# A change to a kernel

A Trainium2 kernel in raw Bass. Each change is traced through the code before it is run; then its result is given, and at the end why.

## The inputs

From the reference program:

~~~python
D_MODEL = 1024
BATCH = 1
SEQ = 256
DEPTH = 2
SSD_EXPAND = 2
SSD_INNER = SSD_EXPAND * D_MODEL
SSD_HEAD_DIM = 64
SSD_HEADS = SSD_INNER // SSD_HEAD_DIM
SSD_GROUPS = 4
SSD_STATE = 128
SSD_CONV = 5
SSD_CHUNK = 128
SSD_CONV_CH = SSD_INNER + 2 * SSD_GROUPS * SSD_STATE
DIFF_HEAD_DIM = 64
DIFF_HEADS = D_MODEL // (2 * DIFF_HEAD_DIM)
DIFF_WIDTH = DIFF_HEADS * 2 * DIFF_HEAD_DIM
Q_BLOCK = 128
ROPE_THETA = 10000.0
MEM_TOKENS = 256
CROSS_HEADS = 4
CROSS_HEAD_DIM = D_MODEL // CROSS_HEADS
CROSS_WIDTH = CROSS_HEADS * CROSS_HEAD_DIM
N_BRANCH = 3
IN_COLS = (SSD_INNER + SSD_CONV_CH + 2 * SSD_HEADS + 4 * DIFF_WIDTH
           + 2 * CROSS_WIDTH + N_BRANCH * D_MODEL)
DEEPNORM_ALPHA = (2 * DEPTH) ** 0.25
DEEPNORM_BETA = (8 * DEPTH) ** -0.25
NORM_EPS = 1e-5
N_META = 16
CONV_GROUPS = 8
CONV_GROUP_DIM = 64
D_CONV = CONV_GROUPS * CONV_GROUP_DIM
CONV_WIDTH = 3
MLA_HEADS = 8
QK_NOPE = 64
QK_ROPE = 32
V_HEAD = 64
Q_LORA = 256
KV_LORA = 128
NEG_INF = -1e30
def setup_inputs(seed=0):
    out = dict(first_inputs(seed))
    for name, value in second_inputs(seed + 1).items():
        if name != "x":
            out[name + "_2"] = value
    return out
def setup_inputs(seed=0):
    import zlib
    import numpy as np
    out = dict(_drawn_inputs(seed))
    spreads = {}
    factors = {'mem': 6.403,
     'conv_b': 8.0,
     'd_skip': 8.0,
     'ssd_norm_w': 8.0,
     'diff_lam': 8.0,
     'diff_norm_w': 8.0,
     'w_mem_kv': 6.037,
     'w_br_cross': 6.103,
     'gate_b': 8.0,
     'ln_g': 3.697,
     'ln_b': 3.611,
     'mix_b_gate_2': 8.0,
     'q_norm_g_2': 8.0,
     'kv_norm_g_2': 8.0}
    for name, (base, spread) in spreads.items():
        noise = np.random.default_rng([zlib.crc32(name.encode()), seed]).standard_normal(out[name].shape)
        drawn = base * np.exp(spread * noise) if base else spread * noise
        out[name] = __import__('jax').numpy.asarray(drawn.astype(out[name].dtype))
    for name, factor in factors.items():
        out[name] = (out[name] * factor).astype(out[name].dtype)
    return out
~~~

## The kernel

This version passes the check below. Parts that the changes do not touch are left out, as marked.

~~~python
import math
from contextlib import ExitStack
import concourse.bass as bass
from concourse import mybir
import numpy as np
F32 = mybir.dt.float32
F32R = mybir.dt.float32r
I32 = mybir.dt.int32
ACT = mybir.ActivationFunctionType
ALU = mybir.AluOpType
AXX = mybir.AxisListType.X
ds = bass.ds
P = 128
D = 1024
KT = D // P
DEPTH = 2
SEQ = 256
META = 16
TOK2 = META + SEQ
TOK_TILES = [(0, 128), (128, 128), (256, 16)]
SSD_INNER, SSD_HEADS, GROUPS, HEADS_PER_GROUP = 2048, 32, 4, 8
# ... lines 22 to 27 left out
CQ0 = DQ0 + 4 * D
CG0 = CQ0 + D
GL0 = CG0 + D
# ... lines 31 to 37 stand in the diff
D_FF = 2816
FT = D_FF // P
CONV2 = 512
# ... lines 41 to 45 left out
PB_CONVB, PB_NORM, PB_GATE, PB_LNG, PB_LNB, PB_DNW = 0, 24, 40, 64, 72, 80
PB_ROWS = 81
PA_ROWS = CONV_TAPS * CONV_TILES
PC_LNG, PC_LNB, PC_GATE, PC_CONV, PC_QN, PC_KVN = 0, 24, 48, 64, 76, 78
PC_ROWS = 79
K_ID = 0
K_MU = K_ID + P
K_ML = K_MU + 2 * P
K_ONES = K_ML + 2 * P
K_MEAN = K_ONES + P
K_ROT = K_MEAN + P
# ... lines 57 to 64 left out
K_COLS = K_SUB + P
PARAM_LOADS = 1 + DEPTH * 18
RAW = 2
PARTS = 4
UNIT_INC = 32
LO_CREDIT = 3
SETUP_H = 15
L1_Q, L1_H = 42, 80
A_Q, B_Q, C_Q, D_Q = 0, 16, 32, 40
A_H, B_H, C_H, D_H = 0, 32, 64, 76
BASE2_Q, BASE2_H = DEPTH * L1_Q, SETUP_H + DEPTH * L1_H
L2_Q, L2_H = 46, 92
DN_Q = 11
M1_Q, M3_Q, M4_Q, M5_Q, F2_Q = 17, 21, 25, 27, 29
M1_H, M3_H, M4_H, M5_H, F2_H = 26, 34, 54, 62, 66
# ... lines 80 to 121 left out
def build(nc, a):
    ctx = ExitStack()
    with ctx:
# ... lines 125 to 134 left out
        const = sb("const", [P, K_COLS])
        xT = sb("xT", [P, KT, TOK2])
# ... lines 137 to 160 left out
        ps = [ctx.enter_context(nc.psum_tensor(f"ps{i}", [P, 512], F32)) for i in range(8)]
        def view(buf, at, n, w):
            return buf[:, at:at + n * w].rearrange("p (n w) -> p n w", w=w)
        ident = const[:, K_ID:K_ID + P]
# ... lines 165 to 198 left out
        xbc = cut(6, SEQ)
        xbc_t = cut(2, SEQ)
        z_t, z_silu = cut(2, SEQ), cut(4, SEQ)
        xs_tok = cut(2, 512)
# ... lines 203 to 225 left out
        squares = cut(KT, TOK2)
# ... lines 227 to 239 left out
        wr = [sem(f"weights_in{i}") for i in range(RAW)]
        hi_ready = sem("weights_hi_ready")
        lo_ready = sem("weights_lo_ready")
        gd = sem("tile_done")
        gf = [sem(f"bank_free{i}") for i in range(2)]
# ... lines 245 to 256 left out
        S = {n: sem(n) for n in names.split()}
# ... lines 258 to 266 left out
        def _(sp):
            sp.dma_start(const[:, :], a["constants"]).then_inc(tabs_in, 16)
            sp.dma_start(x_tok, a["x"][0].rearrange("(t p) d -> p t d", p=P)).then_inc(inputs_in, 16)
            sp.dma_start(mem_tok, a["mem"][0].rearrange("(t p) d -> p t d", p=P)).then_inc(inputs_in, 16)
            sp.dma_start(meta_tok[0:META, 0, :], a["meta_tokens_2"]).then_inc(inputs_in, 16)
            def unit(Q, u, l, *pieces):
                moves = [(raw[:, u % RAW, k0:k0 + nk, c0:c0 + n], wcols(name, l, wk, nk, c, n)) for k0, nk, c0, n, name, wk, c in pieces]
                sp.wait_ge(lo_ready, 4 * Q + 2 * u + (LO_CREDIT - 2))
                for dst, src in moves:
                    sp.dma_start(dst, src).then_inc(wr[u % RAW], 16)
# ... lines 277 to 281 left out
            with sp.Fori(0, DEPTH) as l:
                L = l * L1_Q
# ... lines 284 to 305 left out
            def feed_forward(l, Q, up, down):
                with sp.Fori(0, FT // 2) as i:
                    for u in range(2):
                        cols(Q + i, u, l, up, u * D_FF + i * 256)
                with sp.Fori(0, 2) as i:
                    for u in range(6):
                        cols(Q + i * 3 + DN_Q, u, l, down, (u // 3) * 256 + i * 512, (u % 3) * 8, DOWN_KT[u % 3])
            with sp.Fori(0, DEPTH) as l:
                L = l * L2_Q + BASE2_Q
                feed_forward(l, L, "ffn1_w_up_2", "ffn1_w_down_2")
# ... lines 316 to 319 left out
                with sp.Fori(0, 4) as i:
# ... lines 321 to 323 left out
                    sp.wait_ge(gd, l * (2 * L2_H) + i * 10 + (2 * (BASE2_H + M3_H) - 4))
                    sp.dma_start(w_uq, wcols("w_uq_2", l, 0, 2, i * (2 * QD), 2 * QD)).then_inc(S["mla_weights"], 16)
                    sp.dma_start(w_ukv, wcols("w_ukv_2", l, 0, 1, i * 256, 256)).then_inc(S["mla_weights"], 16)
                with sp.Fori(0, 2) as i:
                    for u in range(2):
                        c = u * 256 + i * 512
                        unit(L + i + M4_Q, u, l, (0, 4, 0, 2 * P, "w_br_conv_2", 0, c), (4, 4, 0, 2 * P, "w_br_mla_2", 0, c))
# ... lines 331 to 336 stand in the diff
                sp.dma_start(a["out"][0, t * P:(t + 1) * P, :], out_tok[:, t, :]).then_inc(out_done, 16)
            sp.wait_ge(out_done, 32)
        @block.gpsimd
        def _(pool):
            def add_bias(NL, n):
                pool.wait_ge(S["bias_ready"], NL + 1)
                for o in range(KT):
                    pool.wait_ge(S["x_ready"], NL * KT + KT + o + 1)
                    x = xT[:, o, TOK2 - n:TOK2]
# ... lines 346 to 352 left out
        def _(pe):
            mm = pe.matmul
            def bank(T, k):
                pe.wait_ge(gf[k % 2], T + k // 2 + 1)
# ... lines 357 to 362 left out
            def read(T, k):
                pe.wait_ge(gf[k % 2], T + k // 2 + 2)
            def split(Q, p):
                pe.wait_ge(lo_ready, 4 * Q + p + 1 + LO_CREDIT)
# ... lines 367 to 371 left out
            def proj(Q, T, k, p, x, n=SEQ, j0=0, nk=KT, ready=None):
                bank(T, k)
                split(Q, p)
                for j in range(j0, j0 + nk):
                    if ready is not None:
                        pe.wait_ge(S["x_ready"], ready + j + 1)
                    m = passes(ps[k % 2][:, 0:n], p % PARTS, j, x, j, j == j0, j == j0 + nk - 1)
# ... lines 379 to 383 left out
            def mean_part(T, o, n):
                read(T, o)
                m = mm(ps[2][:, 0:n], const[:, K_SUB:K_SUB + P], xT[:, o, TOK2 - n:TOK2], start=(o == 0), stop=(o == SUB - 1))
# ... lines 387 to 403 stand in the diff
            def turn(srcs):
                nonlocal k
                pe.wait_ge(gf[k % 2], k // 2 + 1)
                at = 0
                for s in srcs:
                    r, c = s.shape
                    m = pe.transpose(ps[k % 2][0:c, at:at + r], s, const[0:r, K_ID:K_ID + r])
# ... lines 411 to 420 left out
            for rows_x, n in ((rows_a, PA_ROWS), (rows_b, PB_ROWS), (rows_c, PC_ROWS)):
# ... lines 422 to 425 left out
            with pe.Fori(0, DEPTH) as l:
                L, LH = l * L1_Q, l * L1_H + SETUP_H
# ... lines 428 to 437 left out
                with pe.Fori(0, GROUPS) as g:
                    Q, T, G = L + g * 4 + A_Q, LH + g * 8 + A_H, l * GROUPS + g
# ... lines 440 to 442 left out
                    for p in (2, 3):
                        square_sum(p, G * 4 + p - 1)
                    pe.wait_ge(S["a_staged"], G + 1)
# ... lines 446 to 451 left out
                    mm(ps[7][0:8, P:SEQ], a_group[:, 1, 0, :], tri_le, start=False, stop=True)
                    mm(ps[7][0:8, SEQ:2 * SEQ], a_group[:, 1, 1, :], ml, start=True, stop=False)
# ... lines 454 to 470 stand in the diff
                        sel = const[0:8, K_ID + j:K_ID + j + 1].to_broadcast([8, P])
                        for d in range(2):
                            m = mm(ps[2 + j % 2][:, d * SEQ:(d + 1) * SEQ], sel, cum_row[0:8, d, :], start=True, stop=True)
                        m.then_inc(S["bc_done"], 1)
                    def head(j):
# ... lines 476 to 481 stand in the diff
                        w = decay[:, j % 2, :]
                        mm(out, x[0], w[:, 0:256], start=True, stop=False, skip_group_check=True)
# ... lines 484 to 488 left out
                    for j in range(HEADS_PER_GROUP):
# ... lines 490 to 494 left out
                        if j in (5, 7):
                            square_sum((j - 5) // 2, G * 4 + (j - 5) // 2 + 3)
# ... lines 497 to 579 left out
                with pe.Fori(0, 4) as i:
                    Q, T = L + i * 2 + C_Q, LH + i * 3 + C_H
# ... lines 582 to 595 left out
                pe.wait_ge(S["merged_ready"], l * 4 + 4)
                def project_out(Q, T, NL, x, n):
                    for o in range(KT):
# ... lines 599 to 607 stand in the diff
                    for k in range(4):
                        proj(Q + i, T + i * 2, k, k, x2, TOK2, ready=NL * KT if k == 0 else None)
                pe.wait_ge(S["h_ready"], f * FT + FT)
                for n in range(4):
                    for u in range(3):
                        for o in range(2):
                            if u == 0:
                                bank(T + FT, 2 * n + o)
                            p = 6 * n + 2 * u + o
                            split(Q + DN_Q, p)
                            for j in range(DOWN_KT[u]):
# ... lines 619 to 631 stand in the diff
                Q, T = L + M1_Q, LH + M1_H
                for k in range(6):
                    proj(Q, T, k, k, x2, TOK2, ready=NL * KT + KT if k == 0 else None)
# ... lines 635 to 638 left out
                read(T, 3)
                mm(ps[4][0:QD, 0:TOK2], const[0:QD, K_ROT2:K_ROT2 + QD], kr_raw[0:QD, :], start=True,
# ... lines 641 to 643 left out
                with pe.Fori(0, 4) as i:
                    pe.wait_ge(S["lat_ready"], l + 1)
                    pe.wait_ge(S["kr_ready"], l + 1)
                    Q, T, N = L + i + M3_Q, LH + i * 5 + M3_H, l * 4 + i
# ... lines 648 to 654 left out
                    pe.wait_ge(gf[1], T + 3)
# ... lines 656 to 708 left out
            for k in range(4):
                pe.wait_ge(gf[k % 2], T + k // 2 + 1)
# ... lines 711 to 715 left out
        def _(act):
            def fn(out, in_, f, **kw):
                return act.activation(out, in_, f, **kw)
            def copy(out, in_, scale=1.0):
                return act.activation(out, in_, ACT.Copy, scale=scale)
            def done(T, k):
                act.wait_ge(gd, T * 2 + k + 1)
            def split(Q, p):
                if p % 2 == 0:
                    act.wait_ge(wr[p // 2 % RAW], (Q + p // PARTS + 1) * UNIT_INC)
                copy(w_hi[:, p % PARTS, :, :], raw[:, p // 2 % RAW, :, (p % 2) * P:(p % 2 + 1) * P]).then_inc(hi_ready, 1)
            def split_after(Q, T, k, p):
                done(T, k)
                split(Q, p)
            def first_squares(NL, b_col, params, n):
                copy(norm_bias[:, :], params[:, ds(b_col, KT)]).then_inc(S["bias_ready"], 1)
# ... lines 732 to 744 stand in the diff
                fn(rstd_in[:, 0:n], rstd[:, 0:n], ACT.Sqrt, bias=const[:, K_EPS + eps:K_EPS + eps + 1]).then_inc(S["rstd_ready"], 1)
                for o in range(KT):
                    act.wait_ge(S["ln_scaled"], NL * KT + o + 1)
                    fn(x_hi[:, o, c], xT[:, o, c], ACT.Identity, bias=norm_bias[:, o:o + 1]).then_inc(S["x_hi_ready"], 1)
            taps, pb_, pc_ = [t[:, :, :].rearrange("p l n -> p (l n)") for t in (pa_all, pb_all, pc_all)]
# ... lines 750 to 754 left out
            for l in range(DEPTH):
                load(rows_a[0:PA_ROWS, l, :], a["conv_w"][l].rearrange("k (t p) -> (k t) p", p=P))
                for at, src in ((PB_CONVB, a["conv_b"][l]), (PB_NORM, a["ssd_norm_w"][l]), (PB_LNG, a["ln_g"][l]),
                                (PB_LNB, a["ln_b"][l]), (PB_DNW, a["diff_norm_w"][l])):
# ... lines 759 to 761 left out
                for at, src in ((PC_LNG, a["ln_g_2"][l]), (PC_LNB, a["ln_b_2"][l]), (PC_GATE, a["mix_b_gate_2"][l]),
# ... lines 763 to 774 left out
            for c, n in ((META, SEQ), (0, META)):
                for f in range(KT):
                    done(0, k)
                    copy(xT[:, f, c:c + n], ps[k % 2][:, 0:n]).then_inc(gf[k % 2], 1)
                    k += 1
            for b in range(2):
                act.wait_ge(gf[b], k // 2 + 1)
            for h in range(2):
                copy(x_hi[:, 4 * h:4 * h + 4, :], xT[:, 4 * h:4 * h + 4, :]).then_inc(S["x_hi_ready"], 4)
            for f in range(KT):
                done(0, k)
                copy(mem_hi[:, f, :], ps[k % 2][:, 0:SEQ]).then_inc(S["mem_hi_ready"], 1)
                k += 1
            act.wait_ge(params_in, 16 * PARAM_LOADS)
            fn(neg_a[:, :, :], neg_a[:, :, :], ACT.Exp).then_inc(S["nega_exp"], 1)
            act.wait_ge(S["lam_dot"], 1)
            fn(stats[:, 4:8], stats[:, 0:4], ACT.Exp).then_inc(S["lam_exp"], 1)
            for dst, pieces in ((pa_all, ((0, PA_ROWS, 0.5),)),
                                (pb_all, ((PB_CONVB, PB_NORM, 0.5), (PB_NORM, PB_GATE, 1.0), (PB_GATE, PB_LNG, 0.5), (PB_LNG, PB_ROWS, 1.0))),
                                (pc_all, ((0, PC_GATE, 1.0), (PC_GATE, PC_CONV, 0.5), (PC_CONV, PC_ROWS, 1.0)))):
                for l in range(DEPTH):
                    done(0, k)
                    for lo, hi, s in pieces:
                        m = copy(dst[:, l, lo:hi], ps[k % 2][:, lo:hi], s)
                    m.then_inc(gf[k % 2], 1)
                    k += 1
# ... lines 801 to 810 stand in the diff
                    Q, T, G = L + g * 4 + A_Q, LH + g * 8 + A_H, l * GROUPS + g
                    def conv_tanh(j):
                        act.wait_ge(S["conv_acc"], G * 6 + j + 1)
                        if j >= 2:
                            act.wait_ge(S["conv_ready"], G * 6 + j - 1)
                        fn(xbc_t[:, j % 2, :], xbc[:, j, :], ACT.Tanh).then_inc(S["conv_tanh"], 1)
                    zeros = view(const, K_CAUS2, 6, 2)
                    copy(conv_in[:, :, 0:2], zeros)
                    copy(conv_in[:, :, 2 + SEQ:4 + SEQ], zeros)
                    for j in range(6):
                        done(T, j)
                        copy(conv_in[:, j, 2:2 + SEQ], ps[j % 2][:, 0:SEQ]).then_inc(gf[j % 2], 1)
                        act.drain()
                        first = g * 4 + j if j < 4 else g + 16 + 4 * (j - 4)
                        fn(xbc[:, j, :], conv_in[:, j, 0:SEQ], ACT.Identity, scale=taps[:, ds(l * PA_ROWS + first, 1)],
                           bias=pb_[:, ds(l * PB_ROWS + first + PB_CONVB, 1)]).then_inc(S["first_tap"], 1)
# ... lines 827 to 829 left out
                    def z_tile(j):
                        done(T, 6 + j)
                        copy(z_silu[:, j, :], ps[j % 2][:, 0:SEQ])
                        if j >= 2:
                            act.wait_ge(S["conv_ready"], G * 6 + j + 3)
                        fn((z_t if j < 2 else xbc_t)[:, j % 2, :], ps[j % 2][:, 0:SEQ], ACT.Tanh, scale=0.5).then_inc(gf[j % 2], 1)
                        split(Q, 6 + j + 4)
                    act.wait_ge(S["row_done"], G + 1)
                    copy(cum_group[:, :, :, :].rearrange("p t d h -> p (t d h)"), ps[4][:, 0:32])
                    copy(cum_row[0:8, :, :].rearrange("p d s -> p (d s)"), ps[7][0:8, :]).then_inc(S["row_ready"], 1)
# ... lines 840 to 849 stand in the diff
                        act.wait_ge(S["bc_done"], G * 8 + j + 1)
                        for d, t, to, of in cuts:
                            m = fn(expo[:, j % 2, to], ps[2 + j % 2][:, of], ACT.Relu, scale=-1.0, bias=cum_group[:, t, d, j:j + 1])
                        m.then_inc(S["expo_ready"], 1)
                        act.drain()
                        if j >= 2:
                            act.wait_ge(S["y_done"], G * 8 + j - 1)
                        fn(decay[:, j % 2, :], expo[:, j % 2, :], ACT.Exp, scale=-1.0).then_inc(S["decay_ready"], 1)
                    def gate(j):
                        done(T, 10 + j)
# ... lines 860 to 871 stand in the diff
                            z_tile(3)
# ... lines 873 to 882 stand in the diff
                    Q, T, N = L + i * 4 + B_Q, LH + i * 8 + B_H, l * 4 + i
                    def evac(k, out, scale=1.0):
                        done(T, k)
                        copy(out, ps[k % 2][:, 0:SEQ], scale).then_inc(gf[k % 2], 1)
# ... lines 887 to 914 left out
                    for h in range(2):
                        act.wait_ge(S["mix_turned"], N * 2 + h + 1)
                        copy(p_mixT[h].rearrange("p a b -> p (a b)"), ps[6 + h][:, :]).then_inc(S["mixT_ready"], 1)
                    for e in range(2):
                        done(T, 12 + e)
                        fn(dg[:, e, :], ps[e][:, 0:SEQ], ACT.Tanh, scale=0.5).then_inc(S["dg_tanh"], 1)
# ... lines 921 to 927 left out
                    fn(cg_t[:, 0, :], ps[0][:, 0:SEQ], ACT.Tanh, scale=0.5).then_inc(S["cg_tanh"], 1)
                    split(Q, 18)
                    act.wait_ge(S["pv_done"], N + 1)
                    fn(o_sq, ps[2][:, :], ACT.Square).then_inc(S["o_squared"], 1)
                    done(T, 15)
                    fn(cg_t[:, 1, :], ps[1][:, 0:SEQ], ACT.Tanh, scale=0.5).then_inc(S["cg_tanh"], 1)
                    split(Q, 19)
                    act.wait_ge(S["cturned"], N + 1)
                    copy(pcT.rearrange("p a b -> p (a b)"), ps[5][:, :]).then_inc(S["cT_ready"], 1)
                    act.wait_ge(S["o_var"], N + 1)
                    fn(o_rs, o_rs2, ACT.Sqrt).then_inc(S["o_rsq"], 1)
                act.wait_ge(S["ssd_ready"], l + 1)
                for c in range(8):
# ... lines 941 to 943 left out
                    copy(y_hi[:, 4 * c:4 * c + 4, :], y_all[:, 4 * c:4 * c + 4, :]).then_inc(S["y_hi_ready"], 1)
                with act.Fori(0, 4) as i:
                    Q, T = L + i * 2 + C_Q, LH + i * 3 + C_H
                    for p, k in ((4, 0), (5, 1), (6, 0), (7, 1), (8, 2), (9, 3), (10, 4), (11, 5)):
# ... lines 948 to 958 stand in the diff
                        fn(ff_t[:, j, :], ps[j][:, 0:TOK2], ACT.Tanh, scale=0.5).then_inc(S["ff_tanh"], 1)
                        split(Q + i, j + 4)
                    for j in range(2):
# ... lines 962 to 984 stand in the diff
                    copy(out, ps[k % 2][0:m, 0:TOK2], scale).then_inc(gf[k % 2], 1)
                for k in range(3):
                    evac(T, k, lat_raw[:, k, :])
                    split(Q, k + 4)
                act.drain()
                fn(lat_sq, lat_raw, ACT.Square).then_inc(S["lat_squared"], 1)
# ... lines 991 to 996 left out
                fn(lat_rs[:, 0:2, :], lat_rs[:, 0:2, :], ACT.Sqrt).then_inc(S["lrs_ready"], 1)
# ... lines 998 to 1003 left out
                copy(y2_hi[:, 0:4, :], y_conv).then_inc(S["conv2_hi"], 1)
                with act.Fori(0, 4) as i:
                    Q, T, N = L + i + M3_Q, LH + i * 5 + M3_H, l * 4 + i
                    def gate(j):
                        done(T, 6 + j)
                        fn(gate2[:, ds(i * 4 + j, 1), :].rearrange("p a s -> p (a s)"), ps[j % 2][:, 0:TOK2], ACT.Tanh, scale=0.5,
                           bias=pc_[:, ds(row + i * 4 + (PC_GATE + j), 1)]).then_inc(gf[j % 2], 1)
# ... lines 1011 to 1016 left out
                    copy(v2_tok[:, 0, :], ps[0][:, 0:2 * VH]).then_inc(gf[0], 1)
                    done(T, 5)
                    copy(v2_tok[:, 1, :], ps[1][:, 0:2 * VH])
                    copy(v2_tok[0:META, 2, :], ps[1][0:META, 2 * VH:4 * VH]).then_inc(gf[1], 1)
                    gate(0)
                    gate(1)
                    for h in range(2):
# ... lines 1024 to 1027 left out
                        fn(p_h2[0:META, h, :], s_m2[0:META, h, :], ACT.Exp, bias=stats[0:META, 34 + 3 * h:35 + 3 * h],
# ... lines 1029 to 1031 left out
                    for h in range(2):
                        act.wait_ge(S["p2_turned"], N * 2 + h + 1)
                        copy(pT[:, h, 0:2 * TOK2 - P], ps[6 + h][:, 0:2 * TOK2 - P])
                        copy(pT[0:META, h, 2 * TOK2 - P:2 * TOK2 - P + META],
                             ps[6 + h][0:META, 2 * TOK2 - P:2 * TOK2 - P + META]).then_inc(S["p2T_ready"], 1)
                    act.wait_ge(S["pv2_done"], N + 1)
                    copy(y2_hi[:, ds(i + 4, 1), :].rearrange("p a s -> p (a s)"), ps[2][:, 0:TOK2]).then_inc(S["mla_hi"], 1)
                with act.Fori(0, 2) as i:
                    Q, T = L + i + M4_Q, LH + i * 4 + M4_H
                    for j in range(2):
                        for p in (2 * j, 2 * j + 1):
                            split_after(Q, T, 2 * p + 1, p + 4)
                        act.wait_ge(S["merged_sum"], l * 4 + i * 2 + (4 * DEPTH + j + 1))
# ... lines 1045 to 1054 stand in the diff
                copy(out_tok[:, k // 2, (k % 2) * 512:(k % 2) * 512 + 512], ps[k % 2][:, :]).then_inc(gf[k % 2], 1)
        @block.vector
        def _(v):
            tt, ts, stt = v.tensor_tensor, v.tensor_scalar, v.scalar_tensor_tensor
            taps, pb_, pc_ = [t[:, :, :].rearrange("p l n -> p (l n)") for t in (pa_all, pb_all, pc_all)]
            def done(T, k):
                v.wait_ge(gd, T * 2 + k + 1)
            def read(T, k):
                v.wait_ge(gf[k % 2], T + k // 2 + 2)
# ... lines 1064 to 1067 left out
            def wide(x, n):
                return x.unsqueeze(1).to_broadcast([P, n, x.shape[1]])
            def x_rest(h):
                t = slice(4 * h, 4 * h + 4)
                tt(x_lo[:, t, :], xT[:, t, :], xh_f[:, t, :], ALU.subtract).then_inc(S["x_ready"], 4)
            def split(Q, p):
                v.wait_ge(hi_ready, 4 * Q + p + 1)
                tt(w_lo[:, p % PARTS, :, :], raw[:, p // 2 % RAW, :, (p % 2) * P:(p % 2 + 1) * P], wh_f[:, p % PARTS, :, :],
                   ALU.subtract).then_inc(lo_ready, 1)
            for s in (gf[0], gf[1], S["att_ready"], S["cross_ready"], S["mla_ready"]):
                v.sem_inc(s, 1)
            v.sem_inc(lo_ready, LO_CREDIT)
# ... lines 1080 to 1082 left out
            v.sem_inc(S["x_full"], 1)
            v.sem_inc(S["y_squared"], 2)
            for f in range(KT):
                v.wait_ge(S["mem_hi_ready"], f + 1)
                tt(mem_lo[:, f, :], ps[f % 2][:, 0:SEQ], mem_hi[:, f, :].bitcast(F32), ALU.subtract).then_inc(gf[f % 2], 1)
# ... lines 1088 to 1125 left out
            def sum_tile(T, NL, o, scale, n):
# ... lines 1127 to 1129 left out
                c, p = slice(TOK2 - n, TOK2), ps[o % 2][:, 0:n]
                if o < SUB:
                    stt(xT[:, o, c], xT[:, o, c], scale, p, ALU.mult, ALU.add).then_inc(gf[o % 2], 1)
                else:
                    tt(xT[:, o, c], xT[:, o, c], p, ALU.add).then_inc(gf[o % 2], 1)
            def centre(NL, scale, n):
# ... lines 1136 to 1158 stand in the diff
                    stt(x_lo[:, o, c], xT[:, o, c], params[:, ds(b_col + o, 1)], xh_f[:, o, c], ALU.add,
                        ALU.subtract).then_inc(S["x_ready"], 1)
                for o in range(KT):
                    stt(xT[:, o, c], xT[:, o, c], params[:, ds(g_col + o, 1)], rstd[:, 0:n], ALU.mult,
                        ALU.mult).then_inc(S["ln_scaled"], 1)
                    if o >= 2:
                        lower(o - 2)
# ... lines 1166 to 1176 stand in the diff
                    v.wait_ge(S["dt_done"], l * 2 + t + 1)
                    tt(dt_x[:, 0, t * 64:(t + 1) * 64], ps[2 + t][:, 0:64], bias_l, ALU.add)
                v.drain()
# ... lines 1180 to 1202 left out
                with v.Fori(0, GROUPS) as g:
                    Q, T, G = L + g * 4 + A_Q, LH + g * 8 + A_H, l * GROUPS + g
# ... lines 1205 to 1208 left out
                    def conv(j):
                        first = g * 4 + j if j < 4 else g + 16 + 4 * (j - 4)
                        v.wait_ge(S["first_tap"], G * 6 + j + 1)
# ... lines 1212 to 1218 left out
                    def conv_silu(j):
                        v.wait_ge(S["conv_tanh"], G * 6 + j + 1)
                        stt(xbc[:, j, :], xbc_t[:, j % 2, :], 1.0, xbc[:, j, :], ALU.add, ALU.mult).then_inc(S["conv_ready"], 1)
# ... lines 1222 to 1232 left out
                    v.wait_ge(S["cb_done"], G + 1)
# ... lines 1234 to 1240 left out
                    def weigh(j):
                        v.wait_ge(S["decay_ready"], G * 8 + j + 1)
# ... lines 1243 to 1246 left out
                    def gate_y(p):
                        v.drain()
                        v.wait_ge(S["y_done"], G * 8 + 2 * p + 2)
# ... lines 1250 to 1277 left out
                v.sem_inc(S["ssd_ready"], 1)
                with v.Fori(0, 4) as i:
# ... lines 1280 to 1312 left out
                    def silu_gate(k, e, t_buf, out, ready):
                        v.wait_ge(S[ready], N * 2 + e + 1)
                        stt(out[:, e, :], t_buf[:, e, :], 1.0, ps[k % 2][:, 0:SEQ], ALU.add, ALU.mult).then_inc(gf[k % 2], 1)
# ... lines 1316 to 1345 left out
                for c in range(8):
                    v.wait_ge(S["y_hi_ready"], l * 8 + c + 1)
                    t = slice(4 * c, 4 * c + 4)
                    tt(y_lo[:, t, :], y_all[:, t, :], y_hi[:, t, :].bitcast(F32), ALU.subtract).then_inc(S["y_split"], 1)
                with v.Fori(0, 4) as i:
                    Q, T = L + i * 2 + C_Q, LH + i * 3 + C_H
                    v.drain()
                    for b in range(3):
                        for o in range(2):
                            done(T, 2 * b + o)
                            stt(part[:, 2 * b + o, :], flat(gate1[:, ds(i * 2 + b * KT + o, 1), :]), 1.0, ps[o][:, 0:SEQ],
                                ALU.add, ALU.mult).then_inc(gf[o], 1)
# ... lines 1358 to 1364 left out
                    v.wait_ge(S["merged_hi"], l * 4 + i + 1)
                    tt(x_lo[:, ds(i * 2, 2), META:TOK2], m_sum, xh_f[:, ds(i * 2, 2), META:TOK2], ALU.subtract).then_inc(S["merged_ready"], 1)
                for o in range(KT):
# ... lines 1368 to 1377 stand in the diff
                        v.wait_ge(S["ff_tanh"], f * FT + i * 2 + j + 1)
                        stt(ff_g[:, j, :], ff_t[:, j, :], 1.0, ps[j][:, 0:TOK2], ALU.add, ALU.mult).then_inc(gf[j], 1)
                        split(Q + i, j + 4)
                    v.drain()
                    for j in range(2):
                        done(T + i * 2, 2 + j)
                        tt(ff_h[:, j, :], ff_g[:, j, :], ps[j][:, 0:TOK2], ALU.mult).then_inc(gf[j], 1)
                        split(Q + i, j + 6)
                        v.wait_ge(S["h_hi_ready"], f * FT + i * 2 + j + 1)
                        tt(flat(h_lo[:, ds(i * 2 + j, 1), :]), ff_h[:, j, :], flat(hh_f[:, ds(i * 2 + j, 1), :]),
# ... lines 1388 to 1405 stand in the diff
                v.wait_ge(S["lsum_done"], l + 1)
                ts(lat_rs[:, 0, :], ps[2][:, 0:TOK2], 1.0 / 256, RMS_EPS, ALU.mult, ALU.add)
# ... lines 1408 to 1412 left out
                rot = slice(NOPE, QD)
                v.wait_ge(S["krot_done"], l + 1)
                tt(kr_t[rot, 0, :], ps[4][rot, 0:TOK2], const[rot, K_SIN2:K_SIN2 + TOK2], ALU.mult)
                tt(kr_t[rot, 1, :], kr_raw[rot, :], const[rot, K_COS2:K_COS2 + TOK2], ALU.mult)
# ... lines 1417 to 1421 left out
                for k in range(3):
                    m = stt(lat[:, k, :], lat_raw[:, k, :], pc_[:, ds(row + (PC_QN + k), 1)], lat_rs[:, k // 2, :], ALU.mult, ALU.mult)
# ... lines 1424 to 1427 left out
                for k in range(4):
                    read(T, 8 + k)
                    done(T, 12 + k)
                    tt(cu[:, k, 2:2 + TOK2], c_in[:, k, :], ps[k % 2][:, 0:TOK2], ALU.mult).then_inc(gf[k % 2], 1)
# ... lines 1432 to 1444 left out
                tt(y2_lo[:, 0:4, :], y_conv, y2_hi[:, 0:4, :].bitcast(F32), ALU.subtract).then_inc(S["conv2_ready"], 1)
                with v.Fori(0, 4) as i:
# ... lines 1447 to 1478 left out
                    tt(flat(y2_lo[:, ds(i + 4, 1), :]), ps[2][:, 0:TOK2], flat(mla_f[:, ds(i, 1), :]), ALU.subtract).then_inc(S["mla_ready"], 1)
                with v.Fori(0, 2) as i:
                    Q, T = L + i + M4_Q, LH + i * 4 + M4_H
                    for j in range(2):
                        v.drain()
                        for o in range(2):
                            for b in range(2):
                                done(T, 4 * j + 2 * o + b)
                                stt(part2[:, 2 * b + o, :], flat(gate2[:, ds(i * 4 + (b * KT + 2 * j + o), 1), :]), 1.0,
                                    ps[b][:, 0:TOK2], ALU.add, ALU.mult).then_inc(gf[b], 1)
# ... lines 1489 to 1494 left out
                        tt(x_lo[:, t, :], m_sum2, xh_f[:, t, :], ALU.subtract).then_inc(S["merged_ready"], 1)
                for o in range(KT):
                    if o == SUB:
                        centre(NL + 1, 2 * ALPHA, TOK2)
# ... lines 1499 to 1505 stand in the diff
        "w_uq_2", "kv_norm_g_2", "w_ukv_2", "w_br_conv_2", "w_br_mla_2", "w_o_2", "ffn2_w_up_2", "ffn2_w_down_2",
        "ln_g_2", "ln_b_2"]
# ... lines 1508 to 1522 left out
~~~

## The check

Each version is built for the chip and then run in the instruction-level simulator with its race detector on. The run must end, and the outputs must be finite and agree with the reference within bounds. A version can fail by a data race, a semaphore race, a deadlock, NaN or inf, wrong values, a read of memory that it has not written, or a refusal by the build. The simulator fills memory that was never written with NaN and refuses most reads of bytes that still belong to an earlier tile.

## Change 1, to the kernel above

~~~diff
--- before.py
+++ after.py
@@ -31,7 +31,7 @@
 CONV_TAPS, CONV_TILES = 5, 24
 DIFF_DIM, CROSS_DIM = 64, 256
 ALPHA = (2 * DEPTH) ** 0.25
-SUB = 6
+SUB = 4
 NORM_EPS, RMS_EPS = 1e-5, 1e-6
 ROPE_THETA = 10000.0
 LAMBDA_INIT = [0.8 - 0.6 * math.exp(-0.3 * n) for n in range(DEPTH)]
@@ -331,6 +331,8 @@
                 for u in range(4):
                     cols(L + M5_Q, u, l, "w_o_2", u * 256)
                 feed_forward(l, L + F2_Q, "ffn2_w_up_2", "ffn2_w_down_2")
+            for slot in range(RAW):
+                sp.sem_inc(wr[slot], UNIT_INC)
             for t in range(2):
                 for b in range(2):
                     sp.wait_ge(gf[b], BASE2_H + DEPTH * L2_H + t + 2)
@@ -387,17 +389,15 @@
                 if o == SUB - 1:
                     m.then_inc(S["mean_done"], 1)
             def square_part(NL, o, n):
-                if o % 3 == 0 or o == KT - 1:
-                    pe.wait_ge(S["sq_ready"], NL * 4 + o // 3 + 1 + (o == KT - 1))
-                return mm(ps[3][:, 0:n], const[:, K_MEAN:K_MEAN + P], squares[:, o, 0:n], start=(o == 0), stop=(o == KT - 1))
-            def norm_sums(T, NL, n):
-                for o in range(SUB, KT):
-                    read(T, o)
-                    m = mm(ps[4][:, 0:n], const[:, K_MEAN:K_MEAN + P], xT[:, o, TOK2 - n:TOK2], start=(o == SUB), stop=(o == KT - 1))
-                m.then_inc(S["off_done"], 1)
-                for o in range(SUB, KT):
-                    m = square_part(NL, o, n)
-                m.then_inc(S["var_done"], 1)
+                pe.wait_ge(S["sq_ready"], NL * 6 + (o // 2 + 1 if o < SUB else o - 1))
+                m = mm(ps[3][:, 0:n], const[:, K_MEAN:K_MEAN + P], squares[:, o, 0:n], start=(o == 0), stop=(o == KT - 1))
+                if o == KT - 1:
+                    m.then_inc(S["var_done"], 1)
+            def off_part(T, o, n):
+                read(T, o)
+                m = mm(ps[4][:, 0:n], const[:, K_MEAN:K_MEAN + P], xT[:, o, TOK2 - n:TOK2], start=(o == SUB), stop=(o == KT - 1))
+                if o == KT - 1:
+                    m.then_inc(S["off_done"], 1)
             pe.wait_ge(tabs_in, 16)
             pe.wait_ge(inputs_in, 48)
             k = 0
@@ -454,17 +454,16 @@
                     mm(ps[7][0:8, SEQ:SEQ + P], a_group[:, 0, 1, :], tri_ge, start=False, stop=True).then_inc(S["row_done"], 1)
                     for k in range(4, 9):
                         proj(Q, T, k, k, x1)
+                    pe.wait_ge(S["row_ready"], G + 1)
                     pe.wait_ge(S["conv_ready"], G * 6 + 4)
                     for t in range(2):
                         for j in range(4):
-                            m = pe.transpose(ps[2 + t][:, j * P:(j + 1) * P], xbc[:, j, t * P:(t + 1) * P], ident)
+                            m = pe.transpose(ps[4 + 3 * t][:, j * P:(j + 1) * P], xbc[:, j, t * P:(t + 1) * P], ident)
                         m.then_inc(S["xs_turned"], 1)
                     pe.wait_ge(S["conv_ready"], G * 6 + 6)
                     for t in range(2):
                         m = mm(ps[6][:, t * SEQ:(t + 1) * SEQ], xbc[:, 4, t * P:(t + 1) * P], xbc[:, 5, :], start=True, stop=True)
                     m.then_inc(S["cb_done"], 1)
-                    pe.wait_ge(S["xs_ready"], G * 2 + 2)
-                    pe.wait_ge(S["row_ready"], G + 1)
                     def spread_rows(j):
                         if j >= 2:
                             pe.wait_ge(S["expo_ready"], G * 8 + j - 1)
@@ -476,6 +475,8 @@
                         p = j // 2
                         if j % 2 == 0 and p >= 2:
                             pe.wait_ge(S["y_gated"], G * 4 + p - 1)
+                        if j == 0:
+                            pe.wait_ge(S["xs_ready"], G * 2 + 2)
                         pe.wait_ge(S["w_ready"], G * 8 + j + 1)
                         out = ps[4 + 2 * (p % 2)][(j % 2) * 64:(j % 2) * 64 + 64, 0:SEQ]
                         x = [xs_tok[:, t, j * 64:(j + 1) * 64] for t in range(2)]
@@ -599,9 +600,17 @@
                         proj(Q, T, o, o, x, n)
                         if 0 < o <= SUB:
                             mean_part(T, o - 1, n)
-                    for o in range(SUB):
-                        square_part(NL, o, n)
-                    norm_sums(T, NL, n)
+                        if o == 6:
+                            for k in range(SUB):
+                                square_part(NL, k, n)
+                            off_part(T, 4, n)
+                            off_part(T, 5, n)
+                    for k in (4, 5):
+                        square_part(NL, k, n)
+                    for k in (6, 7):
+                        off_part(T, k, n)
+                    for k in (6, 7):
+                        square_part(NL, k, n)
                 project_out(L + D_Q, LH + D_H, l, x1, SEQ)
             def feed_forward(f, Q, T, NL):
                 with pe.Fori(0, FT // 2) as i:
@@ -619,13 +628,20 @@
                                 k = 8 * u + j
                                 m = passes(ps[o][:, 0:TOK2], p % PARTS, j, hidden, k, k == 0, k == FT - 1)
                             m.then_inc(S["down_part"] if u < 2 else gd, 1)
-                        for o in range(2):
-                            if u == 0 and n:
-                                mean_part(T + FT, 2 * n - 2 + o, TOK2)
-                        if u == 1 and n == 3:
+                        for o in (2 * n - 2, 2 * n - 1):
+                            if u == 0 and 0 <= o < SUB:
+                                mean_part(T + FT, o, TOK2)
+                            if u == 0 and o >= SUB:
+                                off_part(T + FT, o, TOK2)
+                            if u == 1 and o >= SUB:
+                                square_part(NL, o, TOK2)
+                        if u == 0 and n == 3:
                             for o in range(SUB):
                                 square_part(NL, o, TOK2)
-                norm_sums(T + FT, NL, TOK2)
+                for o in (6, 7):
+                    off_part(T + FT, o, TOK2)
+                for o in (6, 7):
+                    square_part(NL, o, TOK2)
             with pe.Fori(0, DEPTH) as l:
                 L, LH, NL = l * L2_Q + BASE2_Q, l * L2_H + BASE2_H, l * 3 + DEPTH
                 feed_forward(l * 2, L, LH, NL)
@@ -732,13 +748,15 @@
                 c = slice(TOK2 - n, TOK2)
                 for h in range(2):
                     act.wait_ge(S["centred"], NL * 2 + h + 1)
-                    t = slice(3 * h, 3 * h + 3)
+                    t = slice(2 * h, 2 * h + 2)
                     fn(squares[:, t, 0:n], xT[:, t, c], ACT.Square).then_inc(S["sq_ready"], 1)
+            def square(T, o, n):
+                act.wait_ge(gf[o % 2], T + o // 2 + 2)
+                fn(squares[:, o, 0:n], xT[:, o, TOK2 - n:TOK2], ACT.Square).then_inc(S["sq_ready"], 1)
             def layer_norm(T, NL, eps, n):
                 c = slice(TOK2 - n, TOK2)
-                for o in range(SUB, KT):
-                    act.wait_ge(gf[o % 2], T + o // 2 + 2)
-                    fn(squares[:, o, 0:n], xT[:, o, c], ACT.Square).then_inc(S["sq_ready"], 1)
+                for o in (6, 7):
+                    square(T, o, n)
                 act.wait_ge(S["off_done"], NL + 1)
                 fn(off2[:, 0:n], ps[4][:, 0:n], ACT.Square).then_inc(S["off_squared"], 1)
                 act.wait_ge(S["var_ready"], NL + 1)
@@ -801,10 +819,10 @@
             act.wait_ge(S["angles_ready"], 1)
             fn(sinT[:, :], red[:, 0, :], ACT.Sin)
             fn(cosT[:, :], red[:, 1, :], ACT.Sin).then_inc(S["rope_ready"], 1)
+            for p in range(PARTS):
+                split(0, p)
             with act.Fori(0, DEPTH) as l:
                 L, LH = l * L1_Q, l * L1_H + SETUP_H
-                for p in range(PARTS):
-                    split(L + A_Q, p)
                 act.wait_ge(S["dt_pre"], l + 1)
                 fn(dt_x[:, 2, :], dt_x[:, 1, :], ACT.Exp).then_inc(S["dt_exp"], 1)
                 with act.Fori(0, GROUPS) as g:
@@ -840,10 +858,9 @@
                     z_tile(0)
                     z_tile(1)
                     conv_tanh(5)
-                    z_tile(2)
                     for t in range(2):
                         act.wait_ge(S["xs_turned"], G * 2 + t + 1)
-                        copy(xs_tok[:, t, :], ps[2 + t][:, :]).then_inc(S["xs_ready"], 1)
+                        copy(xs_tok[:, t, :], ps[4 + 3 * t][:, :]).then_inc(S["xs_ready"], 1)
                     cuts = ((0, 0, slice(0, 256), slice(0, 256)), (0, 1, slice(256, 384), slice(128, 256)),
                             (1, 0, slice(384, 512), slice(256, 384)), (1, 1, slice(512, 768), slice(256, 512)))
                     def decays(j):
@@ -860,12 +877,13 @@
                         fn(gate1[:, ds(g * 6 + j, 1), :].rearrange("p a s -> p (a s)"), ps[j % 2][:, 0:SEQ], ACT.Tanh, scale=0.5,
                            bias=pb_[:, ds(l * PB_ROWS + g * 6 + (PB_GATE + j), 1)]).then_inc(gf[j % 2], 1)
                         split(Q, 10 + j + 4)
-                    def square(p):
+                    def square_y(p):
                         act.wait_ge(S["y_gated"], G * 4 + p + 1)
                         act.wait_ge(S["ssq_done"], l * 18 + g * 4 + p + 1)
                         fn(y_sq[:, p % 2, :], y_ssd[:, ds(g * 4 + p, 1), :].rearrange("p a s -> p (a s)"),
                            ACT.Square).then_inc(S["y_squared"], 1)
                     decays(0)
+                    z_tile(2)
                     decays(1)
                     for j in range(HEADS_PER_GROUP):
                         if j == 0:
@@ -873,10 +891,10 @@
                         elif j < 7:
                             gate(j - 1)
                         if j in (3, 5, 7):
-                            square((j - 3) // 2)
+                            square_y((j - 3) // 2)
                         if j + 2 < HEADS_PER_GROUP:
                             decays(j + 2)
-                    square(3)
+                    square_y(3)
                 act.wait_ge(S["ssd_var"], l + 1)
                 fn(rs_ssd[:, 0, :], rs_ssd[:, 1, :], ACT.Sqrt).then_inc(S["ssd_rs"], 1)
                 with act.Fori(0, 4) as i:
@@ -948,11 +966,15 @@
                         split_after(Q, T, k, p)
                     act.wait_ge(S["merged_sum"], l * 4 + i + 1)
                     copy(x_hi[:, ds(i * 2, 2), META:TOK2], m_sum).then_inc(S["merged_hi"], 1)
-                for o in range(4):
+                for o in range(KT):
                     split_after(L + D_Q, LH + D_H, o, o + 4)
-                first_squares(l, l * PB_ROWS + PB_LNB, pb_, SEQ)
+                    if o == 5:
+                        first_squares(l, l * PB_ROWS + PB_LNB, pb_, SEQ)
+                    if o == 6:
+                        square(LH + D_H, 4, SEQ)
+                        square(LH + D_H, 5, SEQ)
                 layer_norm(LH + D_H, l, 0, SEQ)
-            def feed_forward(f, Q, T, NL, b_col, ahead):
+            def feed_forward(f, Q, T, NL, b_col):
                 with act.Fori(0, FT // 2) as i:
                     for j in range(2):
                         done(T + i * 2, j)
@@ -962,23 +984,22 @@
                         split_after(Q + i, T + i * 2, 2 + j, j + 6)
                         act.wait_ge(gf[j], T + i * 2 + 3)
                         copy(h_hi[:, ds(i * 2 + j, 1), :].rearrange("p a s -> p (a s)"), ff_h[:, j, :]).then_inc(S["h_hi_ready"], 1)
-                for r in range(4 * 6 - 4 + ahead):
-                    if r == 20:
+                for r in range(4 * 6):
+                    if r == 14:
                         first_squares(NL, b_col, pc_, TOK2)
+                    if r == 18:
+                        square(T + FT, 4, TOK2)
+                        square(T + FT, 5, TOK2)
                     n, u, o = r // 6, r % 6 // 2, r % 2
                     if u < 2:
                         act.wait_ge(S["down_part"], f * 16 + (4 * n + 2 * u + o + 1))
                     else:
                         done(T + FT + n, o)
                     split(Q + DN_Q, r + 4)
-                if not ahead:
-                    first_squares(NL, b_col, pc_, TOK2)
                 layer_norm(T + FT, NL, 1, TOK2)
             with act.Fori(0, DEPTH) as l:
                 L, LH, NL, row = l * L2_Q + BASE2_Q, l * L2_H + BASE2_H, l * 3 + DEPTH, l * PC_ROWS
-                for p in range(PARTS):
-                    split(L, p)
-                feed_forward(l * 2, L, LH, NL, row + PC_LNB, PARTS)
+                feed_forward(l * 2, L, LH, NL, row + PC_LNB)
                 Q, T = L + M1_Q, LH + M1_H
                 def evac(T, k, out, scale=1.0, m=P):
                     done(T, k)
@@ -1045,10 +1066,13 @@
                         copy(x_hi[:, ds(i * 4 + 2 * j, 2), :], m_sum2).then_inc(S["merged_hi"], 1)
                 for o in range(KT):
                     split_after(L + M5_Q, LH + M5_H, o, o + 4)
-                    if o == SUB:
+                    if o == 5:
                         first_squares(NL + 1, row + (PC_LNB + KT), pc_, TOK2)
+                    if o == 6:
+                        square(LH + M5_H, 4, TOK2)
+                        square(LH + M5_H, 5, TOK2)
                 layer_norm(LH + M5_H, NL + 1, 0, TOK2)
-                feed_forward(l * 2 + 1, L + F2_Q, LH + F2_H, NL + 2, row + (PC_LNB + 2 * KT), 0)
+                feed_forward(l * 2 + 1, L + F2_Q, LH + F2_H, NL + 2, row + (PC_LNB + 2 * KT))
             T = BASE2_H + DEPTH * L2_H
             for k in range(4):
                 done(T, k)
@@ -1136,23 +1160,25 @@
                 c = slice(TOK2 - n, TOK2)
                 v.wait_ge(S["mean_done"], NL + 1)
                 for h in range(2):
-                    t = xT[:, 3 * h:3 * h + 3, c]
-                    tt(t, t, wide(ps[2][:, 0:n], 3), ALU.subtract).then_inc(S["centred"], 1)
+                    t = xT[:, 2 * h:2 * h + 2, c]
+                    tt(t, t, wide(ps[2][:, 0:n], 2), ALU.subtract).then_inc(S["centred"], 1)
                 t = xT[:, SUB:KT, c]
                 stt(t, t, scale, wide(ps[2][:, 0:n], KT - SUB), ALU.mult, ALU.subtract)
                 v.drain()
             def layer_norm(NL, g_col, b_col, params, n):
                 c = slice(TOK2 - n, TOK2)
-                def less_offset(h):
-                    t = xT[:, 4 * h:4 * h + 4, c]
-                    tt(t, t, wide(ps[4][:, 0:n], 4), ALU.subtract)
+                def less_offset(o):
+                    t = xT[:, o:o + 2, c]
+                    tt(t, t, wide(ps[4][:, 0:n], 2), ALU.subtract)
                 v.wait_ge(S["off_squared"], NL + 1)
                 less_offset(0)
                 v.wait_ge(S["var_done"], NL + 1)
                 tt(rstd[:, 0:n], ps[3][:, 0:n], off2[:, 0:n], ALU.subtract).then_inc(S["var_ready"], 1)
-                less_offset(1)
+                less_offset(2)
                 v.wait_ge(S["rstd_ready"], NL + 1)
                 v.reciprocal(rstd[:, 0:n], rstd_in[:, 0:n])
+                less_offset(4)
+                less_offset(6)
                 v.drain()
                 def lower(o):
                     v.wait_ge(S["x_hi_ready"], NL * KT + KT + o + 1)
@@ -1166,11 +1192,11 @@
                 lower(KT - 2)
                 lower(KT - 1)
             v.wait_ge(S["rope_ready"], 1)
+            for p in range(PARTS):
+                split(0, p)
             with v.Fori(0, DEPTH) as l:
                 L, LH = l * L1_Q, l * L1_H + SETUP_H
                 v.memset(y_sq, 0.0)
-                for p in range(PARTS):
-                    split(L + A_Q, p)
                 bias_l = flat(dt_bias[:, ds(l, 1), :])
                 nega_l = flat(neg_a[:, ds(l, 1), :])
                 for t in range(2):
@@ -1368,10 +1394,9 @@
                     if o == SUB:
                         centre(l, 2 * ALPHA, SEQ)
                     sum_tile(LH + D_H, l, o, 2 * ALPHA, SEQ)
-                    if o < 4:
-                        split(L + D_Q, o + 4)
+                    split(L + D_Q, o + 4)
                 layer_norm(l, l * PB_ROWS + PB_LNG, l * PB_ROWS + PB_LNB, pb_, SEQ)
-            def feed_forward(f, Q, T, NL, g_col, b_col, ahead):
+            def feed_forward(f, Q, T, NL, g_col, b_col):
                 with v.Fori(0, FT // 2) as i:
                     for j in range(2):
                         v.drain()
@@ -1388,18 +1413,15 @@
                            ALU.subtract).then_inc(S["h_ready"], 1)
                 for n in range(4):
                     for r in range(6):
-                        if n == 3 and r == 2:
+                        if n == 2 and r == 2:
                             centre(NL, 4 * ALPHA, TOK2)
                         if r >= 4:
                             sum_tile(T + FT, NL, 2 * n + r - 4, 4 * ALPHA, TOK2)
-                        if 6 * n + r < 20 + ahead:
-                            split(Q + DN_Q, 6 * n + r + 4)
+                        split(Q + DN_Q, 6 * n + r + 4)
                 layer_norm(NL, g_col, b_col, pc_, TOK2)
             with v.Fori(0, DEPTH) as l:
                 L, LH, NL, row = l * L2_Q + BASE2_Q, l * L2_H + BASE2_H, l * 3 + DEPTH, l * PC_ROWS
-                for p in range(PARTS):
-                    split(L, p)
-                feed_forward(l * 2, L, LH, NL, row + PC_LNG, row + PC_LNB, PARTS)
+                feed_forward(l * 2, L, LH, NL, row + PC_LNG, row + PC_LNB)
                 Q, T = L + M1_Q, LH + M1_H
                 for k in range(5):
                     split(Q, k + 4)
@@ -1499,7 +1521,7 @@
                     sum_tile(LH + M5_H, NL + 1, o, 2 * ALPHA, TOK2)
                     split(L + M5_Q, o + 4)
                 layer_norm(NL + 1, row + (PC_LNG + KT), row + (PC_LNB + KT), pc_, TOK2)
-                feed_forward(l * 2 + 1, L + F2_Q, LH + F2_H, NL + 2, row + (PC_LNG + 2 * KT), row + (PC_LNB + 2 * KT), 0)
+                feed_forward(l * 2 + 1, L + F2_Q, LH + F2_H, NL + 2, row + (PC_LNG + 2 * KT), row + (PC_LNB + 2 * KT))
 _INS = ["x", "mem", "positions", "w_in", "conv_w", "conv_b", "dt_bias", "a_log", "d_skip", "ssd_norm_w", "diff_lam",
         "diff_norm_w", "w_mem_kv", "w_br_ssd", "w_br_diff", "w_br_cross", "gate_b", "w_out", "ln_g", "ln_b",
         "meta_tokens_2", "ffn1_w_up_2", "ffn1_w_down_2", "mix_w_in_2", "mix_b_gate_2", "conv_w_2", "q_norm_g_2",
~~~

### Trace

1. The diff, in order.
 - `SUB` goes from 6 to 4, which moves the split between `ps[2]` mean parts and `ps[4]` offset parts.
 - sp adds `sem_inc(wr[slot], UNIT_INC)` for both slots after its last layer loop.
 - PE: `norm_sums` becomes `off_part` and `square_part`, with `sq_ready` counted in sixes.
 - PE, SSD group: the xs transposes move from `ps[2]`/`ps[3]` to `ps[4]`/`ps[7]`; the `row_ready` wait moves up and `xs_ready` moves into `head(0)`.
 - PE, `project_out` and `feed_forward`: the partial sums move in between the projections.
 - ACT: `first_squares` covers 2+2 tiles and a new `square` handles tiles 4 to 7. The four prologue splits happen once, and every phase end now splits four weights ahead. `z_tile(2)` moves after `decays(0)`; the old `square` is renamed `square_y`.
 - Vector: `centre` works on pairs, `less_offset` on four pairs, and splits run ahead as on ACT.

2. `sq_ready`. `first_squares` increments twice, and `square` once for each of tiles 4, 5, 6 and 7, so 6 per norm. `square_part` waits for NL*6 plus 1, 1, 2, 2 for o=0..3 and 3, 4, 5, 6 for o=4..7. Every wait names the increment that wrote its tile.

3. Does `project_out` lock? PE at o=4 runs `mean_part(3)`, giving `mean_done`. Vector at o=4 runs `centre`, then the sum. ACT at o=5 splits 9, then squares the centred tiles. PE at o=6 first issues proj 6, whose bank needs sum 4 only, then `square_part` 0..3 and `off_part` 4, 5. ACT at o=6 splits 10 first, then waits for sums 4 and 5 (`gf` T+4 on each bank); the vector has both without needing that ACT work. PE takes `square_part` 4, 5 after o=7. No cycle.

4. `feed_forward`. Mean parts 0,1 run at n=1 and 2,3 at n=2, u=0. The vector centres at n=2, r=2, before sums 4 and 5 at r=4, 5. ACT at r=14 waits for `centred`; the vector's preceding split 17 came from ACT's r=13. ACT at r=18 waits for sums 4 and 5, whose last groups need weights through p=17, already split. PE takes `square_part` 0..3 after u=0 of n=3 and 4, 5 after u=1; ACT posts those at r=18 before p=22, and PE's u=1 uses p=20, 21. No cycle.

5. Is `xT` changed under a reader? `less_offset(0)` waits for `off_squared`, which ACT posts after `off_done` and after its own squares. The off parts and squares therefore finish before any subtraction. The four pairs cover tiles 0..7 before `v.drain()`. Accumulation stays in separate banks: mean in 2, squares in 3, offset in 4.

6. Banks 4 and 7 in the SSD group. `cum_group` reads `ps[4]` and `cum_row` reads `ps[7]`, and `row_ready` is posted on the second copy. PE now waits for it before transposing, so the old contents have been taken. Head 0 writes y into `ps[4]` only after `xs_ready` G*2+2. `spread_rows(0)` writes `ps[2]` with no wait for j<2. The previous group's last reads there were `expo` 6 and 7; heads 6 and 7 waited for `w_ready`, downstream of `decay_ready`. Closed.

7. `z_tile(2)` after `decays(0)`: `decays(0)` waits for `bc_done` G*8+1 from `spread_rows(0)`, behind `cb_done` on PE and needing nothing of `z_tile(2)`. Projection 8 also came earlier. The exact vector order there is left out; the printed dependencies form no cycle.

8. Do the ahead splits use the right counters? In stage one, o=4..7 gives p=8..11 at `L + D_Q`, so Q index D_Q+2 = 42 = `L1_Q`: the next layer's first four, or `BASE2_Q` after the last layer. In stage two, r=20..23 gives p=24..27 at `F2_Q + DN_Q` = 40, index 46 = `L2_Q`. Both chain. After the last layer no such unit is loaded, and ACT's `wr[p // 2 % RAW]` wait asks for one further 32 on each slot. The new sp increments supply that.

9. What can those increments also satisfy? Take N as the value wr[1]/32 has after all real units. The last real load is u=5, i=1: it fills slot 1 for p=22, 23, and its pieces bring `wr[1]` from (N-1)*32 to N*32 by DMA completion. Its printed gate is `sp.wait_ge(lo_ready, 4 * Q + 2 * u + (LO_CREDIT - 2))`, which only shows the slot's former pair, p=18, 19, was split. After `dma_start(...).then_inc(wr[u % RAW], 16)` is issued, sp goes straight to `sp.sem_inc(wr[slot], UNIT_INC)`. Nothing between waits for the loads.

10. Is there an order hidden in the queue? The Trainium skill's DMA page ("DMA: Bandwidth & Descriptors") says only the full increment means all data landed and that two DMAs in flight on one semaphore can pass a wait early. The sp increment is a sequencer action, not behind the transfer. ACT's real wait for p=22, made at r=18, is `wr[1] >= N*32`. With the DMA still out, (N-1)*32 + 32 from sp meets it, and the copy to `w_hi` reads `raw[:, 1]` while it is being filled. The same holds for slot 0 and p=20: unit u=4 was issued one unit earlier, and the gate for u=5 proves p=18, 19 split, not that u=4 landed.

11. Does a later event order them after all? The `gf` waits on sp that would prove the last sums done come after the increments, in the `for t in range(2)` loop. ACT's wait at N*32 can be met by either the DMA increments or sp's, with no edge between them. Even on a schedule where the load lands first, that order comes from timing. Every earlier wait is safe, since sp reaches the increments only behind the last unit's gate, which shows p=18, 19 split.

12. Weighing. Norm counters, bank moves and ahead indices close. The unordered increment is present on every schedule as a semaphore hazard; the stale or racing read of `raw` follows only if the load is late. The forecast is that the race detector reports the semaphore race on `wr`, with a data race on `raw` as the second possibility. The remaining doubt is whether the detector objects when timing happens to bring the load in first.

Verdict before the run: it fails with a semaphore race (chance of passing: 17 in 100).

### Result

The version failed with a semaphore race.

~~~text
SemaphoreRace: SP (I-1057) increments semaphore 102:weights_in0 from 5632 to 5664 and is not ordered after Activation (I-7954)'s wait for it >= 5632, which can be met by SP (I-1034) (incremented it to 5616), SP (I-1039) (incremented it to 5632) and also by this update: on hardware the wait may pass after either.
~~~

## Trying a fix

Steps 9 to 11 found this. Slot 0's last unit brings `weights_in0` to 176 * 32 = 5632; SP's unordered `sem_inc` to 5664 can meet Activation's wait instead. SP must first wait for 5632 on each slot, so its increment follows every counted one.

~~~diff
--- before.py
+++ after.py
@@ -333,4 +333,5 @@
                 feed_forward(l, L + F2_Q, "ffn2_w_up_2", "ffn2_w_down_2")
             for slot in range(RAW):
+                sp.wait_ge(wr[slot], (BASE2_Q + DEPTH * L2_Q) * UNIT_INC)
                 sp.sem_inc(wr[slot], UNIT_INC)
             for t in range(2):
~~~

The count is (84 + 2 * 46) * 32 = 5632 on both slots, reached by SP's own issued loads alone, so the new wait cannot lock. Each extra increment then follows all increments that the last real wait counted, and the ahead splits still get 5664. The remaining risk is a second fault hidden in left-out lines, such as a buffer or bank shared with the moved norms or transposes, and it looks small. Chance of passing: 87 in 100.

The patched version passed the check.

The run confirms that the wait before `sem_inc` orders the stand-in increment, and that it does not lock; the patched version was not run on a chip. It cures the fault and keeps the whole change. It gives up only that SP may run on before its last loads land, ahead of output stores that wait for the last sums anyway. That 5632 comes from SP's loads rests partly on `cols`, whose body is left out.

## Why change 1 failed

For a wait for at least a count, an increment that the wait did not count, but that can meet it instead of a counted one, must be ordered after the wait, or after the increments that the wait counted. The first half is in the message; the second is what the patch relies on. The kernel before the change had no such increment on these counters and made no splits past the last unit, so each wait on them was met by DMA completions alone.

A chip could be harmed: the DMA page says only the full increment means landed data, so `w_hi` could be copied from a `raw` slot still filling (not run).

The trace in hindsight. Steps 9 to 11 decided it: sp "goes straight to" the increment, and the wait for N*32 can be met by (N-1)*32 plus sp's 32. N is 176, and the named slot 0 fits step 10's p=20; slot 1 with p=22 is likely the same, but not named.

Step 12's doubt is settled: the detector objected although both loads of slot 0 had already counted. Step 9 assumed that `cols` loads through `unit` and its gate; the body of `cols` is left out. Step 6 leaned on `weigh` and step 7 on the vector order, both partly left out; the patched version keeps those parts of the change and passes, which supports them in the simulator only.

To carry over. When a change adds an increment to a semaphore that is waited on for at least a count, check for each wait that does not count it, but that it can help to meet instead, that it is ordered after the wait, or after the increments which that wait counted; having issued the last load shows neither.
